# A change to a kernel

A Trainium2 kernel in raw Bass. Each change is traced through the code before it is run; then its result is given, and at the end why.

## The inputs

From the reference program:

~~~python
D_MODEL = 1024
BATCH = 1
SEQ = 512
DEPTH = 2
N_MIXERS = 2
N_A_LAYERS = (DEPTH + N_MIXERS - 1) // N_MIXERS
N_B_LAYERS = DEPTH // N_MIXERS
SSM_EXPAND = 2
D_INNER = SSM_EXPAND * D_MODEL
HEAD_DIM = 64
N_HEADS = D_INNER // HEAD_DIM
N_GROUPS = 4
HEADS_PER_GROUP = N_HEADS // N_GROUPS
D_STATE = 128
SSM_CONV = 4
CONV_DIM = D_INNER + 2 * N_GROUPS * D_STATE
D_IN_PROJ = 2 * D_INNER + 2 * N_GROUPS * D_STATE + N_HEADS
CHUNK = 128
DT_MIN = 0.001
DT_MAX = 0.1
CONV_KERNEL = 31
D_FF = -(-8 * D_MODEL // (3 * 256)) * 256
EPS = 1e-5
DEPTH_2 = 1
A_Q_HEADS = 8
A_KV_HEADS = 2
A_GROUP = A_Q_HEADS // A_KV_HEADS
WINDOW = 128
BLOCK = 128
B_HEADS = 4
B_VDIM = 2 * HEAD_DIM
A_WIDTH = A_Q_HEADS * HEAD_DIM
B_WIDTH = B_HEADS * B_VDIM
D_FF_2 = 256 * ((8 * D_MODEL // 3 + 255) // 256)
ROPE_THETA = 10000.0
EPS_2 = 1e-6
N_MOD = 9
NEG = -1e30
IN_COLS = sum(SPLIT_SIZES)
SPLIT_POINTS = tuple(int(v) for v in np.cumsum(SPLIT_SIZES)[:-1])
_drawn_inputs = setup_inputs
def setup_inputs(seed=0):
    out = dict(first_inputs(seed))
    for name, value in second_inputs(seed + 1).items():
        if name != "x":
            out[name + "_2"] = value
    return out
def setup_inputs(seed=0):
    import zlib
    import numpy as np
    out = dict(_drawn_inputs(seed))
    spreads = {}
    factors = {'cv_norm': 2.712,
     'cv_b_pw1': 6.397,
     'cv_dw_b': 3.545,
     'cv_ln_b': 6.996,
     'cv_b_pw2': 4.243,
     'b_mod_2': 3.29,
     'norm_ffn1_2': 8.0,
     'norm_mix_2': 8.0,
     'qn_a_2': 8.0,
     'kn_a_2': 22.417,
     'sink_a_2': 8.0,
     'qn_b_2': 8.0,
     'kn_b_2': 8.0,
     'lam_q1_2': 64.0,
     'lam_k1_2': 64.0,
     'lam_q2_2': 8.0,
     'lam_k2_2': 8.0,
     'subln_b_2': 64.0,
     'norm_ffn2_2': 24.181}
    for name, (base, spread) in spreads.items():
        noise = np.random.default_rng([zlib.crc32(name.encode()), seed]).standard_normal(out[name].shape)
        drawn = base * np.exp(spread * noise) if base else spread * noise
        out[name] = __import__('jax').numpy.asarray(drawn.astype(out[name].dtype))
    for name, factor in factors.items():
        out[name] = (out[name] * factor).astype(out[name].dtype)
    return out
~~~

## The kernel

This version passes the check below. Parts that the changes do not touch are left out, as marked.

~~~python
from contextlib import ExitStack
import numpy as np
import concourse.bass as bass
from concourse import mybir
F32 = mybir.dt.float32
F32R = mybir.dt.float32r
I32 = mybir.dt.int32
ACT = mybir.ActivationFunctionType
ALU = mybir.AluOpType
AX = mybir.AxisListType
MUL, ADD, SUB, MAX, MIN = ALU.mult, ALU.add, ALU.subtract, ALU.max, ALU.min
P = 128
T = 512
# ... lines 14 to 18 left out
NX = 16
K = 31
# ... lines 21 to 148 left out
    def at(self, *key):
        if self.known is None:
            return None, 0
        name, n = self.known[key]
        return self.sems[name], n
# ... lines 154 to 171 left out
    def wait_ge(self, sem, value):
        if value > 0 and value > self.passed.get(id(sem), 0):
            self.passed[id(sem)] = value
            self.e.wait_ge(sem, value)
def build(nc, dram, steps):
    at, noted = steps.at, steps.noted
    stream = []
    with ExitStack() as ctx:
# ... lines 180 to 184 left out
        XH = sb("XH", [P, NX, T], F32R)
        XL = sb("XL", [P, NX, T], F32R)
# ... lines 187 to 202 left out
        s_pe, s_act, s_dve, s_pool = sem("s_pe"), sem("s_act"), sem("s_dve"), sem("s_pool")
# ... lines 204 to 213 left out
        tmp = [tmpm[:, i, :] for i in range(4)]
# ... lines 215 to 224 left out
        def ps(*key):
            return banks[noted("bank", *key)][:, :]
        def cols(a, j):
            return a[:, j:j + 1]
# ... lines 229 to 250 left out
        tokv = alloc(3 * P).rearrange("p (k c n) -> p k c n", k=3, c=4)
        eT = alloc(P).rearrange("p (c n) -> p c n", c=4)
        smallv = alloc(8)
        sel_f = alloc(32)
        place[0] = 0
        ff_t = [alloc(T) for _ in range(4)]
        mod_ring = [alloc(P * NT) for _ in range(3)]
        silu_t = alloc(P * NT)
        crow = arena[:, NA - P * NT:NA]
        place[0] = 0
        W = K - 1 + T + 2
        xp = [alloc(W) for _ in range(NT)]
        cv = [alloc(T) for _ in range(NT)]
        cgl = [alloc(T) for _ in range(3)]
# ... lines 265 to 270 stand in the diff
        ka, va = alloc(T), alloc(T)
        qkb = [[alloc(T) for _ in range(3)] for _ in range(2)]
        sa = [alloc(T) for _ in range(NT)]
        aT = alloc(4 * T)
        tx = [alloc(T) for _ in range(3)]
        gb = tx[0:2] + qa + qkb[0][0:2]
        eB = [alloc(T) for _ in range(2)]
        eA = [alloc(3 * P), acc0, tmp[3]]
        cs = arena[:, NA - 2 * T:NA].rearrange("p (k n) -> p k n", k=2)
        cos, sin = cs[:, 0, :], cs[:, 1, :]
        mixc = arena[:, NA - 2 * T - NM:NA - 2 * T]
        assert place[0] <= NA - 2 * T - NM
        blk, rot, maskA = mixc[:, 0:2], mixc[:, 2:130], vec[:, 0:384]
# ... lines 284 to 293 left out
        for hd in range(4):
            DST |= {(n, hd): qkb[hd % 2][i] for i, n in enumerate("qkv")}
        hcw, hcb, lam = der[:, 0:96], der[:, 96:120], der[:, 120:124]
        hb, hg, hlb = der[:, 0:8], der[:, 8:16], der[:, 16:24]
# ... lines 298 to 329 left out
        SQ = {x: k for k, x in enumerate(SQ_LIST)}
# ... lines 331 to 360 left out
        def pe_program(e):
# ... lines 362 to 389 left out
            def linear(keys, tiles, slots, ready, of, between=None, eager=False):
                bs = [bank(k, o) for k, o in zip(keys, of if isinstance(of, list) else [of] * len(keys))]
                for i, x in enumerate(slots):
                    if between:
                        between(i)
                    if eager and i == 0:
                        first = [weights(t[0]) for t in tiles]
                        w.wait_ge(*at("xhi", *ready(0)[1:]))
                        for b, (wh, wl, c, ends) in zip(bs, first):
                            e.matmul(b, wl, XH[:, x, :], start=True, stop=False)
                            e.matmul(b, wh, XH[:, x, :], start=False, stop=False)
                        w.wait_ge(*at(*ready(0)))
                        for b, (wh, wl, c, ends) in zip(bs, first):
                            p = e.matmul(b, wh, XL[:, x, :], start=False, stop=False)
                            if ends:
                                p.then_inc(*did(("used", c)))
                        continue
                    for key, b, t in zip(keys, bs, tiles):
                        wh, wl, c, ends = weights(t[i])
                        w.wait_ge(*at(*ready(i)))
                        e.matmul(b, wh, XH[:, x, :], start=i == 0, stop=False)
                        e.matmul(b, wh, XL[:, x, :], start=False, stop=False)
                        p = e.matmul(b, wl, XH[:, x, :], start=False, stop=i == len(slots) - 1)
                        marks = [("used", c)] if ends else []
                        if i == len(slots) - 1:
                            marks.append(("sum", *key))
                            steps.note(("chunk", *key), c)
                        if marks:
                            p.then_inc(*did(*marks))
# ... lines 419 to 427 left out
            def sum_of(s, of, second=False):
# ... lines 429 to 436 left out
                token_sums(b, tmp[3], one, False, True).then_inc(*did(("sum", s, "f")))
                if second:
                    w.wait_ge(*at("sq2", s, 7))
                    token_sums(b2, tmp[1], one, False, True).then_inc(*did(("sum", s, "f2")))
# ... lines 441 to 559 left out
            def ffn(n):
                gate, up, down = ffn_tiles(n)
# ... lines 562 to 569 left out
                linear([("gate", n, 0), ("up", n, 0), ("gate", n, 1), ("up", n, 1)], [gate(0), up(0), gate(1), up(1)], X8,
# ... lines 571 to 579 left out
                def back(g, of=ANY):
                    js = GROUPS[g]
                    for m in range(NT):
                        linear([("down", n, g, m)], [[down(j, m) for j in js]], [8 + 4 * (g % 2) + i for i in range(len(js))],
                               lambda i: ("x", "a", n, js[i]), of)
                for g, js in enumerate(GROUPS):
                    for j in js:
                        if j >= 2:
                            linear([("gate", n, j)], [gate(j)], X8, x_at, ANY)
                            linear([("up", n, j)], [up(j)], X8, x_at, ANY)
# ... lines 590 to 605 left out
            def conformer():
# ... lines 607 to 610 left out
                halves = (slice(0, 64), slice(64, 128))
                def taps(i, k0, k1):
                    if k0 == 0:
                        a = {3: 0, 4: 2, 5: 4, 6: 0, 7: 2}[i]
                        tap_banks[i] = bank(("tap", i, 0), (a,)), bank(("tap", i, 1), (a + 1,))
                    a0 = by_pe.index(i) * W
                    w.wait_ge(*at("xp_lo", i))
                    for k in range(k0, k1, 2):
                        wh, wl, c, ends = weights(("taps", 0, i, k))
                        last = k == TAPS[i] - 2
                        for n, (d, x) in enumerate(((wh, fh), (wh, fl), (wl, fh))):
                            for r, b in zip(halves, tap_banks[i]):
                                p = e.matmul(b, d[r, :], x[r, a0 + k + 1:a0 + k + 1 + T], start=k + n == 0, stop=last and n == 2)
                        if ends or last:
                            p.then_inc(*did(*([("used", c)] if ends else []), *([("sum", "tap", i)] if last else [])))
                CB, XB = (0, 1, 2, 3, 4), (5, 6, 7)
                tap_banks = {}
                linear([("pw", 0, 8), ("pw", 0, 0), ("pw", 0, 9), ("pw", 0, 1)], [pw1(8), pw1(0), pw1(9), pw1(1)], X8, x_at,
# ... lines 629 to 632 left out
                for i in range(2, NT):
                    linear([("pw", 0, 8 + i)], [pw1(8 + i)], X8, x_at, CB)
                    linear([("pw", 0, i)], [pw1(i)], X8, x_at, XB if i < IN_PSUM else CB)
                def mean_of_first(i):
                    w.wait_ge(*at("cv", i))
                    p = token_sums(mean0, cv[i], one, i == LN_ORDER[0], i == LN_ORDER[3])
                    if i == LN_ORDER[3]:
                        p.then_inc(*did(("sum", "mean", 0)))
                def mean_of(i):
                    w.wait_ge(*at("cen", i))
                    p = token_sums(mean, cv[i], one, i == LN_ORDER[4], i == LN_ORDER[7])
                    if i == LN_ORDER[7]:
                        p.then_inc(*did(("sum", "mean", 1)))
                def squares_of(i):
                    w.wait_ge(*at("csq", i))
                    token_sums(var, tmp[LN_ORDER.index(i) % 4], one, i == LN_ORDER[0], i == LN_ORDER[7]).then_inc(
# ... lines 649 to 653 left out
                for k, i in enumerate((0, 1, 3, 4)):
# ... lines 655 to 663 left out
                for k, i in enumerate((0, 1, 3, 4)):
# ... lines 665 to 669 left out
                    mean_of(i)
                    squares_of(i)
                w.wait_ge(*at("mean", 1))
                spread(("mw", 1), small("mean", 1), (0,))
                w.wait_ge(*at("var"))
                bank(("t", 0), (1,))
                bank(("t", 1), (7,))
                spread(("vw", 0), small("var"), (2,))
                def y_at(i):
                    return "x", "cv", i
                def pw2(m):
                    return column("cv_w_pw2", 0, m)
                B2 = (3, 4, 5, 6)
# ... lines 683 to 689 stand in the diff
                def x_at(i):
                    return "x", "n1", i
                sum_of("s5", ANY)
                w.wait_ge(*at("rstd", "s5"))
                spread(("s5", "w"), small("s5"), ANY)
                w.wait_ge(s_mix, 32)
                def tiles(n, i):
                    c = {"ka": 4, "va": 5, "q": 6, "k": 10, "v": 14, "ga": 18, "gb": 26}
                    return two(i) if n == "qa" else column("w_in_2", 0, c[n] + i)
                linear([("ka", 0), ("va", 0), ("qa", 0), ("qa", 1)],
                       [tiles("ka", 0), tiles("va", 0), tiles("qa", 0), tiles("qa", 1)], X8, x_at, ANY)
                def turning(n, i):
                    b = bank(("rot", n, i), ANY)
                    w.wait_ge(*at("xs", n, i))
                    e.matmul(b, rot, X_AT[n, i], start=True, stop=True).then_inc(*did(("sum", "rot", n, i)))
                for what, n, i in mixer_order():
                    if what == "l" and n == "ba":
                        linear([("ba", i)], [[("w_branch_a_2", 0, ((64 * k, 64), (64 * (k + 4), 64)), ((i * P, P),))
                                              for k in range(4)]], [8, 9, 10, 11], lambda k: ("x", "oa", k), ANY)
                    elif what == "l":
                        linear([(n, i)], [tiles(n, i)], X8, x_at, ANY)
                    elif what in ("k1", "q1"):
                        b = bank(("tf", n, i), ANY)
                        w.wait_ge(*at("sqr", n, i))
                        token_sums(b, tmp[SQ[n, i] % 2], blk, True, True).then_inc(*did(("sum", "tf", n, i)))
# ... lines 715 to 724 left out
                    elif what == "sA":
                        hd, qb = n, i
                        t, half = hd % 4, slice(64 * (hd // 4), 64 * (hd // 4) + 64)
# ... lines 728 to 751 left out
                    elif what == "sB":
# ... lines 753 to 756 left out
                        for t in range(2):
                            half = slice(64 * t, 64 * t + 64)
# ... lines 759 to 778 left out
                for m in range(NT):
                    linear([("bb", m)], [[wt("w_branch_b_2", 0, k, m) for k in range(4)]], [12, 13, 14, 15],
                           lambda k: ("x", "ob", k), ANY)
                bank(("acc", "s6"), ANY)
                for m in range(NT):
                    linear([("wo", m)], [column("w_out_2", 0, m)], X8, lambda i: ("x", "m", i), ANY)
# ... lines 785 to 791 left out
        def act_program(e):
# ... lines 793 to 796 left out
            def round_weights(*key, ahead=AHEAD):
                while rounded[0] <= min(noted("chunk", *key) + ahead, CHUNKS - 1):
                    c = rounded[0]
                    rounded[0] += 1
                    if hi_on_act(c):
# ... lines 802 to 804 left out
                        A(WH[:, c % NSPL, :], raw[:, c % NRAW, :], ACT.Copy).then_inc(*did(("hi", c)))
            def sum_squares(s, m):
                v, gain, j = SUMS[s]
                w.wait_ge(*h_at(v, m))
                if gain:
                    if m == 0 and BEFORE[s]:
                        w.wait_ge(*at(*BEFORE[s]))
                    A(XH[:, m, :], h[:, m, :], ACT.Copy, scale=V(gain, j + m)).then_inc(*did(("xhi", s, m)))
                if m == 0:
                    A(ps("acc", s) if s != "s0" else acc0, h[:, m, :], ACT.Square).then_inc(*did(("sq", s, m)))
                else:
                    if m > 2:
                        w.wait_ge(*at("acc", s, m - 2))
                    A(tmp[2 + m % 2], h[:, m, :], ACT.Square).then_inc(*did(("sq", s, m)))
                if s == "s4":
# ... lines 820 to 822 left out
                    A(ps("acc2", s) if m == 0 else tmp[m % 2], h[:, m, :], ACT.Square, scale=g).then_inc(*did(("sq2", s, m)))
            def root(key, out, of, eps, scale):
                w.wait_ge(*at("sum", *of))
                A(out, ps(*of)[:, 0:out.shape[1]], ACT.Sqrt, bias=eps_col(eps), scale=scale).then_inc(*did(("sd", *key), ("free", *of)))
            def widen(out, of, key):
                w.wait_ge(*at("sum", *of))
                A(out, ps(*of), ACT.Copy).then_inc(*did(key, ("free", *of)))
            def sqrt_table():
                A(junk, eps_col(EPS), ACT.Sqrt)
            def mamba():
                w.wait_ge(*at("junk"))
                A(junk, junkm[:, 1:2], ACT.Sqrt)
                for m in range(NT):
                    if m == 0:
                        w.wait_ge(s_first, 16)
                        A(WH[:, 0, 0:T], raw[:, 0, 0:T], ACT.Copy).then_inc(*did(("hi", 0, "half")))
                        w.wait_ge(s_gain, 16)
                    elif m == 1:
                        w.wait_ge(s_raw[0], 16)
                        A(WH[:, 0, T:CT * P], raw[:, 0, T:CT * P], ACT.Copy).then_inc(*did(("hi", 0)))
                    elif m % 2 == 0:
                        c = m // 2
                        w.wait_ge(s_raw[c % NRAW], 16 * (c // NRAW + 1))
                        A(WH[:, c, :], raw[:, c % NRAW, :], ACT.Copy).then_inc(*did(("hi", c)))
# ... lines 847 to 862 left out
                def conv(m, n):
# ... lines 864 to 868 left out
                    A(acc, ps("u", m), ACT.Identity, bias=cols(hcb, m), scale=cols(hcw, 72 + m)).then_inc(*did(("ca", m)))
                    due.append((m, acc))
                def gate():
                    while due:
                        m, acc = due.pop()
                        w.wait_ge(*at("cd", m))
                        A(ps("u", m), acc, ACT.Tanh).then_inc(*did(("ct", m)))
                done = 0
                def head(n):
# ... lines 878 to 887 left out
                    A(D, D, ACT.Exp, scale=-1.0).then_inc(*did(("eD", n)))
# ... lines 889 to 896 left out
                for steps.now, (what, g, i) in placed(0, mamba_order()):
# ... lines 898 to 905 left out
                    elif what == "z":
# ... lines 907 to 909 left out
                        A(ps("z", m), zs[i], ACT.Tanh, scale=0.5).then_inc(*did(("zt", m)))
                    elif what == "o":
                        round_weights("o", g, i)
                    elif what == "dt":
                        w.wait_ge(*at("acs"))
                        A(dt_s, acs, ACT.Exp, bias=acs[:, P - 1:P], scale=-1.0).then_inc(*did(("eacs",)))
# ... lines 916 to 918 left out
                    elif what == "dec":
                        w.wait_ge(*at("sum", "dec", 0))
                        A(tokv.rearrange("p k c n -> p (k c n)"), ps("dec", 0)[:, 0:3 * P], ACT.Copy).then_inc(
# ... lines 922 to 924 left out
                    elif what == "A":
# ... lines 926 to 928 left out
                        A(Btok, ps("Bt", g)[:, 0:3 * P], ACT.Copy).then_inc(*did(("Bt", g), ("free", "Bt", g)))
                    elif what == "D":
# ... lines 931 to 933 left out
                        A(Ist[:, 0, :], ps("S", g, 0), ACT.Copy).then_inc(*did(("I", g, 0), ("free", "S", g, 0)))
# ... lines 935 to 946 left out
                    elif what == "I":
                        if g >= 2:
                            w.wait_ge(*at("sum", "o", g - 2, 7))
                        for j in range(4):
                            w.wait_ge(*at("gn", g, j))
                            A(XH[:, 8 + 4 * par + j, :], zs[j], ACT.Copy).then_inc(*did(("xhi", "g", 4 * g + j)))
# ... lines 953 to 958 left out
            def ffn(n):
# ... lines 960 to 964 left out
                if n < 2:
# ... lines 966 to 971 left out
                    if n == 0:
                        w.wait_ge(s_c, 16)
                        A(silu_t, crow, ACT.Tanh, scale=0.5).then_inc(*did(("c_t",)))
# ... lines 975 to 977 left out
                def pair(g, i, j):
                    t = ff_t[j % 4]
                    w.wait_ge(*(at("fy", n, j) if n < 2 else at("sum", "gate", n, j)))
                    if j >= 4:
                        w.wait_ge(*at("fa", n, j - 4))
                    A(t, ps("gate", n, j), ACT.Tanh, scale=0.5).then_inc(*did(("ft", n, j)))
# ... lines 984 to 986 left out
                    A(XH[:, 8 + 4 * (g % 2) + i, :], ps("up", n, j), ACT.Copy).then_inc(*did(("xhi", "a", n, j)))
# ... lines 988 to 998 left out
                for g, js in enumerate(GROUPS):
                    late = []
                    for i, j in enumerate(js):
# ... lines 1002 to 1024 left out
            def final_norm():
                w.wait_ge(*at("sum", "s4", "f"))
                v1, v = small("s4")[:, 0:4], small("s4b")[:, 0:4]
                A(v1, ps("s4", "f")[:, 0:4], ACT.Sqrt, bias=eps_col(EPS), scale=1.0 / (P * NT)).then_inc(*did(("sd", "s4")))
                w.wait_ge(*at("s4v"))
                A(v, v, ACT.Sqrt, bias=cst[:, COFF["eps"] + 2:COFF["eps"] + 3], scale=1.0 / (P * NT)).then_inc(*did(("sd", "s4b")))
                spread_rows(2, ("s4", "w2"))
                widen(rs[0], ("s4", "w"), ("r", "s4"))
            def spread_rows(n, of):
                o = {1: 24, 2: 0, 3: 48}[n]
                bias = modv[:, o:o + 8]
                w.wait_ge(*at("mods", o // NT))
                for j in range(NT):
                    w.wait_ge(*at("nrm", n, j))
                    A(XH[:, j, :], tmp[j % 2], ACT.Identity, bias=cols(bias, j)).then_inc(*did(("xhi", f"n{n}", j)))
# ... lines 1040 to 1053 left out
            def conformer():
# ... lines 1055 to 1058 left out
                def square(i):
# ... lines 1060 to 1063 left out
                    A(tmp[k % 4], cv[i], ACT.Square).then_inc(*did(("csq", i)))
                for i in range(NT):
# ... lines 1066 to 1069 left out
                    A(g, g, ACT.Tanh, bias=cols(hb, i), scale=0.5).then_inc(*did())
                    w.wait_ge(s_act, did.n)
                    A(g, g, ACT.Identity, bias=half_col, scale=0.5).then_inc(*did(("cgt", i)))
                    if TAPS[i]:
# ... lines 1074 to 1076 left out
                        A(fh[:, a0:a0 + K - 1 + T], xp[i][:, 0:K - 1 + T], ACT.Copy).then_inc(*did(("xp_hi", i)))
                        A(cv[i], xp[i][:, K - 1:K - 1 + T], ACT.Identity, bias=V("dw_b", i),
                          scale=V("dw_w", 8 * (K - 1) + i)).then_inc(*did(("cv0", i)))
# ... lines 1080 to 1082 left out
                w.wait_ge(*at("varv"))
                v = small("var")[:, 0:4]
                A(v, v, ACT.Sqrt, bias=eps_col(EPS), scale=1.0 / (P * NT)).then_inc(*did(("sd", "var")))
                A(junk, eps_col(EPS), ACT.Tanh)
                round_weights("p2", 0, ahead=0)
                def gate(i):
                    w.wait_ge(*at("cn", i))
                    if i >= 2:
                        w.wait_ge(*at("cy", i - 2))
                    A(ps("t", i % 2), cv[i], ACT.Tanh, bias=cols(hlb, i), scale=cols(hg, i)).then_inc(*did(("cyt", i)))
                def linear_part(i):
                    A(tmp[i % 4], cv[i], ACT.Identity, bias=cols(hlb, i), scale=cols(hg, i)).then_inc(*did(("zi", i)))
                def high(i):
# ... lines 1096 to 1103 stand in the diff
                    if i + 1 < NT:
                        gate(i + 1)
                    high(i)
                    if i + 1 < NT:
                        linear_part(i + 1)
                sqrt_table()
                for m in range(NT):
                    round_weights("p2", m)
                    sum_squares("s3", m)
            def mixer():
                root(("s5",), small("s5")[:, 0:4], ("s5", "f"), EPS2, 1.0 / (P * NT))
                spread_rows(1, ("s5", "w"))
                w.wait_ge(s_mix, 32)
# ... lines 1117 to 1119 left out
                def copy_in(n, i, scale=None):
# ... lines 1121 to 1125 left out
                    out = A(X_AT[n, i], ps(n, i), ACT.Copy, **({} if scale is None else {"scale": scale}))
                    out.then_inc(*did(("xs", n, i), *((("free", n, i),) if n in ("v", "va") else ())))
                def squares_in(n, i):
# ... lines 1129 to 1131 left out
                    A(tmp[k % 2], ps(n, i), ACT.Square).then_inc(*did(("sqr", n, i)))
                for steps.now, (what, n, i) in placed(5, mixer_order()):
                    if what == "l":
                        round_weights(n, i)
                        if n in ("ga", "gb"):
# ... lines 1137 to 1149 left out
                            A(dst, ps(n, i), ACT.Tanh, scale=0.5).then_inc(*did(("gt", n, i), ("free", n, i)))
# ... lines 1151 to 1157 left out
                    elif what == "v1":
# ... lines 1159 to 1161 left out
                        A(DST[n, i], ps("vt", n, i), ACT.Copy).then_inc(*did(("y", n, i), ("free", "vt", n, i)))
                    elif what == "sA":
# ... lines 1164 to 1168 left out
                        A(eA[u % 3][:, 0:m], eA[u % 3][:, 0:m], ACT.Exp, bias=v[:, 1:2], scale=f, accum_out=v[:, 2:3])
                        A(v[:, 3:4], V("sink", hd), ACT.Exp, bias=v[:, 1:2]).then_inc(*did(("xA", hd, qb)))
                    elif what == "vA":
# ... lines 1172 to 1177 left out
                        A(rs[u % 2][:, 0:m], ps("vA", hd, qb)[:, 0:m], ACT.Copy).then_inc(*did(("pT", hd, qb), ("free", "vA", hd, qb)))
                    elif what == "oA":
                        w.wait_ge(*at("pA", n + 4, 3))
                        w.wait_ge(*at("sum", "down", 2, len(GROUPS) - 1, NT - 1))
                        A(XH[:, 8 + n, :], ps("OA", n), ACT.Copy).then_inc(*did(("xhi", "oa", n)))
                    elif what == "sB":
# ... lines 1184 to 1186 left out
                        for t in range(2):
# ... lines 1188 to 1191 left out
                            A(eB[t], ps("sB", hd, qb, t), ACT.Exp, bias=v[:, t:t + 1], scale=f[:, t:t + 1],
                              accum_out=v[:, 2 + t:3 + t]).then_inc(*did(("xB", hd, qb, t), ("free", "sB", hd, qb, t)))
                    elif what == "tB":
# ... lines 1195 to 1198 left out
                        A(aT.rearrange("p (k q) -> p k q", k=4)[:, :, qb * P:(qb + 1) * P], blocks4(ps("tB", hd, qb)),
                          ACT.Copy).then_inc(*did(("aT", hd, qb), ("free", "tB", hd, qb)))
                    elif what == "pB":
# ... lines 1202 to 1204 left out
                        A(tmp[2], ps("OB", n), ACT.Copy)
# ... lines 1206 to 1209 left out
                    elif what == "mB":
                        w.wait_ge(*at("on", n))
                        A(XH[:, 12 + n, :], tmp[2], ACT.Copy).then_inc(*did(("xhi", "ob", n)))
                for m in range(NT):
# ... lines 1214 to 1217 left out
                    A(XH[:, m, :], sa[m], ACT.Copy).then_inc(*did(("xhi", "m", m)))
# ... lines 1219 to 1230 left out
        def dve_program(e):
            w = Waits(e)
            did = steps.counter("dve")
            TT, TS = e.tensor_tensor, e.tensor_scalar
            def STT(out, a, s, b, op0, op1):
                return e.scalar_tensor_tensor(out=out, in0=a, scalar=s, in1=b, op0=op0, op1=op1)
            def own():
                w.wait_ge(s_dve, did.n)
            def low(slot, src, key, hi=None, free=()):
                w.wait_ge(*at("xhi", *key))
                TT(XL[:, slot, :], src, XH[:, slot, :].bitcast(F32), SUB).then_inc(*did(("x", *key), *free))
            def sum_squares(s, m):
                v, gain, j = SUMS[s]
                if gain:
                    w.wait_ge(*at("xhi", s, m))
                    w.wait_ge(*h_at(v, m))
                    STT(XL[:, m, :], h[:, m, :], V(gain, j + m), XH[:, m, :].bitcast(F32), MUL, SUB).then_inc(*did(("x", s, m)))
                if 1 <= m < NT - 1:
# ... lines 1249 to 1252 left out
                    if s == "s0":
                        TT(acc0, acc0, tmp[2 + m % 2], ADD).then_inc(*did(("acc", s, m)))
                    else:
# ... lines 1256 to 1258 left out
                        TT(acc0 if last else a, a, tmp[2 + m % 2], ADD).then_inc(
                            *did(("acc", s, m), *((("free", "acc", s),) if last else ())))
                    if s == "s4":
# ... lines 1262 to 1265 left out
                        TT(rs[1] if last else b, b, tmp[m % 2], ADD).then_inc(
# ... lines 1267 to 1277 left out
            def add_h(v, m, key, scale=None, bias=None):
# ... lines 1279 to 1283 left out
                if bias is not None:
                    STT(h[:, m, :], ps(*key), bias, h[:, m, :], ADD, ADD).then_inc(*marks)
                elif scale is not None:
                    STT(h[:, m, :], ps(*key), scale, h[:, m, :], MUL, ADD).then_inc(*marks)
                else:
                    TT(h[:, m, :], h[:, m, :], ps(*key), ADD).then_inc(*marks)
            def mamba():
# ... lines 1291 to 1295 left out
                for m in range(NT):
                    if m == 0:
                        w.wait_ge(*at("hi", 0, "half"))
                        TT(WL[:, 0, 0:T], raw[:, 0, 0:T], WH[:, 0, 0:T].bitcast(F32), SUB).then_inc(*did(("split", 0, "half")))
                        w.wait_ge(s_gain, 16)
                    elif m == 1:
                        w.wait_ge(*at("hi", 0))
                        TT(WL[:, 0, T:CT * P], raw[:, 0, T:CT * P], WH[:, 0, T:CT * P].bitcast(F32), SUB).then_inc(*did(("split", 0)))
                    elif m % 2 == 0:
                        c = m // 2
                        w.wait_ge(*at("hi", c))
                        TT(WL[:, c, :], raw[:, c % NRAW, :], WH[:, c, :].bitcast(F32), SUB).then_inc(*did(("split", c)))
# ... lines 1308 to 1311 left out
                TS(hcb, Vs("conv_b", 0, 24), 0.5, None, MUL).then_inc(*did(("half",)))
# ... lines 1313 to 1320 left out
                TS(dt_v, dt_v, V("dt_bias"), None, ADD).then_inc(*did())
                own()
                STT(dt_u, dt_v, -1.0, dt_v, MUL, MIN).then_inc(*did(("dec_u",)))
                def decays():
                    w.wait_ge(*at("exp_u"))
                    TS(dt_s, dt_u, 2.0, None, ADD).then_inc(*did())
# ... lines 1327 to 1333 left out
                    TS(dt_q, dt_s2, 1.0 / 17, None, MUL).then_inc(*did())
                    for k in (15, 13, 11, 9, 7, 5, 3):
                        own()
                        STT(dt_q, dt_q, 1.0 / k, dt_s2, ADD, MUL).then_inc(*did())
                    own()
                    STT(dt_q, dt_q, 1.0, dt_s, ADD, MUL).then_inc(*did())
                    TS(dt_dt, dt_v, 0.0, None, MAX).then_inc(*did())
                    own()
                    STT(dt_dt, dt_q, 2.0, dt_dt, MUL, ADD).then_inc(*did())
                    w.wait_ge(*at("exp_a"))
                    TS(smallv[:, 1:2], smallv[:, 0:1], -1.0, None, MUL).then_inc(*did())
                    own()
                    TS(dt_v, dt_dt, smallv[:, 1:2], None, MUL).then_inc(*did())
# ... lines 1347 to 1349 left out
                    TS(dt_dg, ident, acs[:, P - 1:P], None, MUL).then_inc(*did(("dg",)))
# ... lines 1351 to 1363 left out
                def gates():
                    if due["u"]:
# ... lines 1366 to 1375 left out
                        STT(dst, ps("u", m), 1.0, tmp[n % 2], ADD, MUL).then_inc(*did(("uv", m), ("free", "u", m)))
# ... lines 1377 to 1461 left out
                            TT(Ist[:, c, :], Ist[:, c, :], ps("S", g, c), ADD).then_inc(*did(("I", g, c), ("free", "S", g, c)))
# ... lines 1463 to 1494 left out
            def spread_rows(n, of, gain, v):
                o = {1: 24, 2: 0, 3: 48}[n]
                bias = modv[:, o:o + 8]
                w.wait_ge(*at("gain_f"))
                w.wait_ge(*at("sum", *of))
                for j in range(NT + 1):
                    if j < NT:
# ... lines 1502 to 1504 left out
                        STT(tmp[j % 2], h[:, j, :], cols(gain, j), ps(*of), MUL, MUL).then_inc(
                            *did(("nrm", n, j), *((("free", *of),) if j == NT - 1 else ())))
                    if j:
                        i = j - 1
                        w.wait_ge(*at("xhi", f"n{n}", i))
                        STT(XL[:, i, :], tmp[i % 2], cols(bias, i), XH[:, i, :].bitcast(F32), ADD, SUB).then_inc(
# ... lines 1511 to 1520 left out
            def ffn(n):
                if n == 0:
                    w.wait_ge(*at("c_t"))
                    STT(crow, silu_t, 1.0, crow, ADD, MUL).then_inc(*did())
                    own()
                    TS(crow, crow, 0.5, None, MUL).then_inc(*did())
# ... lines 1527 to 1538 left out
                def pair(g, i, j):
                    t, y, u = ff_t[j % 4], ps("gate", n, j), ps("up", n, j)
                    steps.now = steps.now[0], 20 * g + i + 1
                    w.wait_ge(*at("sum", "gate", n, j))
# ... lines 1543 to 1545 left out
                    STT(t, t, 1.0, y, ADD, MUL).then_inc(*did(("free", "gate", n, j)))
                    w.wait_ge(*at("sum", "up", n, j))
                    if n < 2:
                        STT(u, u, 0.5, r, MUL, MUL).then_inc(*did())
# ... lines 1550 to 1552 left out
                    else:
                        STT(u, t, 0.5, u, MUL, MUL).then_inc(*did(("fa", n, j)))
# ... lines 1555 to 1565 left out
                scale = None if n < 2 else gains[(None, None, 0, 2)[n]][1]
                def back(g, s=None):
                    last_sums(v0 + g, s, 20 * g + 25, lambda m: ("down", n, g, m),
                              scale=lambda m: None if scale is None else cols(scale, m))
# ... lines 1570 to 1582 left out
            def gains_of():
                for i in range(9):
                    w.wait_ge(*at("mods", i))
                for n, (name, sc, g, half) in enumerate((("norm_ffn1", 1, 2, 0.5), ("norm_mix", 4, 5, 1.0), ("norm_ffn2", 7, 8, 0.5))):
                    a, b = gains[n]
                    STT(a, modv[:, 8 * sc:8 * sc + 8], 1.0, Vs(name, 0, 8), ADD, MUL)
                    TS(b, modv[:, 8 * g:8 * g + 8], half, None, MUL).then_inc(*did(("gains", n)))
                w.wait_ge(*at("gains", 2))
                TT(gain_f, gains[0][0], Vs("final_norm", 0, 8), MUL).then_inc(*did(("gain_f",)))
            def final_norm():
                v1, v2 = small("s4")[:, 0:4], small("s4b")[:, 0:4]
                w.wait_ge(*at("sd", "s4"))
                TS(v2, ps("s4", "f")[:, 0:4], EPS2, None, MUL).then_inc(*did(("free", "s4", "f")))
# ... lines 1596 to 1602 left out
            def stream_normed():
                w.wait_ge(*at("r", "s4"))
                for j in range(NT):
                    STT(h[:, j, :], h[:, j, :], V("final_norm", j), rs[0], MUL, MUL).then_inc(*did(("h", 18, j)))
            def tables(k):
                if k == 1:
# ... lines 1609 to 1611 left out
                    TS(t_pos, t_pos, cst[:, COFF["invf"]:COFF["invf"] + 1], None, MUL).then_inc(*did())
                if k in (1, 2):
# ... lines 1614 to 1618 left out
                    TS(t_n, t_pos, 1.0 / (2 * np.pi), 0.25 * (1 - i), MUL, ADD).then_inc(*did())
                    own()
                    TS(t_n, t_n, big, big, ADD, SUB).then_inc(*did())
                    own()
                    STT(r, t_n, -c1, t_pos, MUL, ADD).then_inc(*did())
                    own()
                    STT(r, t_n, -c2, r, MUL, ADD).then_inc(*did())
                    own()
                    STT(r, t_n, -c3, r, MUL, ADD).then_inc(*did())
                    own()
                    if i == 0:
                        TS(r, r, np.pi / 2, None, ADD).then_inc(*did())
                        own()
                    TS(r, r, 3.1415925, -3.1415925, MIN, MAX).then_inc(*did(("ang", i)))
                if k == 3:
# ... lines 1634 to 1642 left out
                    TT(lam[:, 2:3], lam[:, 0:1], lam[:, 1:2], SUB).then_inc(*did())
                    own()
                    TS(lam[:, 3:4], lam[:, 2:3], 0.8 - 0.6, -1.0, ADD, MUL).then_inc(*did(("lam",)))
            def conformer():
# ... lines 1647 to 1656 left out
                def chain(i):
# ... lines 1658 to 1662 left out
                    else:
                        TS(cv[i], x, V("dw_w", 8 * (K - 1) + i), V("dw_b", i), MUL, ADD).then_inc(*did())
                        n = did.n
                        yield
                    for k in range(TAPS[i], K - 1):
                        w.wait_ge(s_dve, n)
                        late = K - 1 - k
                        d = STT(cv[i][:, late:T], x[:, 0:T - late], V("dw_w", 8 * k + i), cv[i][:, late:T], MUL, ADD)
                        d.then_inc(*did(*((("cv", i), ("free", "pw", 0, i)) if k == K - 2 and i < IN_PSUM else ())))
                        n = did.n
                        yield
                def joined(i):
                    w.wait_ge(*at("cv0", i))
                    own()
                    w.wait_ge(*at("sum", "tap", i))
                    n = did.n
                    rows = (slice(0, 64), slice(64, 128))
                    for half, r in enumerate(rows):
                        TT(cv[i][r, :], ps("tap", i, half)[r, :], cv[i][r, :], ADD).then_inc(*did())
                        yield
                    for half, r in enumerate(rows):
                        w.wait_ge(s_dve, n + 1 + half)
                        TT(cv[i][r, 1:T], ps("tap", i, half)[rows[1 - half], 0:T - 1], cv[i][r, 1:T], ADD).then_inc(
                            *did(("free", "tap", i, half), *((("cv", i),) if half else ())))
# ... lines 1687 to 1700 left out
                for i in range(NT):
# ... lines 1702 to 1710 left out
                    if TAPS[i]:
                        STT(xp[i][:, K - 1:K - 1 + T], y, V("b_pw1", i), g, ADD, MUL).then_inc(
                            *did(("glu", i), ("free", "pw", 0, i)))
                    else:
                        STT(y, y, V("b_pw1", i), g, ADD, MUL).then_inc(*did(("glu", i)))
                    more((0, 7, 9, 1, 1, 1, 1, 1)[i])
                    if TAPS[i]:
# ... lines 1718 to 1720 left out
                        TT(fl[:, a0:a0 + n], xp[i][:, 0:n], fh[:, a0:a0 + n].bitcast(F32), SUB).then_inc(*did(("xp_lo", i)))
                        more(8)
                HALF, N = NT // 2, P * NT
                def centre(i):
                    w.wait_ge(*at("cv", i))
                    TT(cv[i], cv[i], ps("mw", 0), SUB).then_inc(*did(("cen", i), *((("free", "mw", 0),) if i == NT - 1 else ())))
# ... lines 1727 to 1737 left out
                TS(v, ps("mean", 0)[:, 0:4], 1.0 / (P * HALF), None, MUL).then_inc(*did(("mean", 0), ("free", "mean", 0)))
# ... lines 1739 to 1751 left out
                TS(m, ps("mean", 1)[:, 0:4], 1.0 / N, None, MUL).then_inc(*did(("mean", 1), ("free", "mean", 1)))
                own()
                STT(v, m, -float(N), m, MUL, MUL).then_inc(*did())
# ... lines 1755 to 1757 left out
                w.wait_ge(*at("sd", "var"))
                e.reciprocal(v, v).then_inc(*did(("var",)))
                def less_mean(i):
                    w.wait_ge(*at("sum", "mw", 1))
                    w.wait_ge(*at("csq", i))
                    TT(cv[i], cv[i], ps("mw", 1), SUB).then_inc(*did(("cl", i), *((("free", "mw", 1),) if i == NT - 1 else ())))
                def scaled(i):
                    w.wait_ge(*at("sum", "vw", 0))
                    w.wait_ge(*at("cl", i))
                    TT(cv[i], cv[i], ps("vw", 0), MUL).then_inc(*did(("cn", i), *((("free", "vw", 0),) if i == NT - 1 else ())))
                def gated(i):
                    w.wait_ge(*at("cyt", i))
                    w.wait_ge(*at("zi", i))
# ... lines 1771 to 1783 stand in the diff
                        scaled(i + 1)
                    gated(i)
                    if i + 2 < NT:
                        less_mean(i + 2)
                    low(8 + i, cv[i], ("cv", i))
                last_sums(11, "s3", 1000, lambda m: ("p2", m), bias=lambda m: V("b_pw2", m))
            def mixer():
                invert(("s5",), small("s5")[:, 0:4])
                spread_rows(1, ("s5", "w"), gains[1][0], 24)
                w.wait_ge(s_mix, 32)
                w.wait_ge(*at("cs", 0))
                for i, (name, f) in enumerate((("qn_a", 0.125), ("kn_a", 1.0), ("qn_b", 0.125), ("kn_b", 1.0))):
                    TS(gq[:, i:i + 1], V(name), f, None, MUL)
                TS(gs, V("subln"), 1.0 - (0.8 - 0.6), None, MUL).then_inc(*did(("gq",)))
                own()
                def unturned(n, i):
# ... lines 1800 to 1802 left out
                    STT(DST[n, i], ps(n, i), gain_of(n), cos, MUL, MUL).then_inc(*did(("free", n, i)))
# ... lines 1804 to 1815 left out
                def finish(keep=0):
                    while len(late) > keep:
                        what, hd, qb = late.pop(0)
                        if what == "sA":
# ... lines 1820 to 1825 left out
                            TS(ex, ex, v[:, 5:6], None, MUL).then_inc(*did(("pr", hd, qb)))
                        else:
# ... lines 1828 to 1832 left out
                            TS(eB[0], eB[0], v[:, 4:5], None, MUL).then_inc(*did())
                            own()
                            STT(eB[0], eB[1], v[:, 1:2], eB[0], MUL, ADD).then_inc(*did(("eB", hd, qb)))
                for steps.now, (what, n, i) in placed(5, mixer_order()):
                    if what not in ("sA", "sB", "tB", "vA", "pA"):
                        finish()
                    if what == "l" and n in ("ga", "gb"):
                        dst = sa[i] if n == "ga" else gb[i]
                        w.wait_ge(*at("gt", n, i))
                        TS(dst, dst, 0.5, 0.5, MUL, ADD).then_inc(*did(("g", n, i)))
# ... lines 1843 to 1852 left out
                    elif what == "sA":
# ... lines 1854 to 1862 left out
                        e.tensor_tensor_reduce(out=ex, in0=ps("sA", hd, qb)[:, 0:m], in1=maskA[:, m0:m0 + m], scale=1.0,
# ... lines 1864 to 1866 left out
                        TS(v[:, 1:2], v[:, 0:1], f, V("sink", hd), MUL, MAX).then_inc(*did())
                        own()
                        TS(v[:, 1:2], v[:, 1:2], -1.0, None, MUL).then_inc(*did(("mA", hd, qb)))
                        late.append((what, hd, qb))
                        finish(1)
                    elif what == "oA":
                        low(8 + n, ps("OA", n), ("oa", n), free=(("free", "OA", n),))
# ... lines 1874 to 1887 left out
                    elif what == "mB":
                        w.wait_ge(*at("sum", "ow", n))
                        STT(tmp[2], tmp[2], gs, ps("ow", n), MUL, MUL).then_inc(*did(("on", n), ("free", "ow", n)))
                        low(12 + n, tmp[2], ("ob", n))
# ... lines 1892 to 1905 left out
        def pool_program(e):
            w = Waits(e)
            did = steps.counter("pool")
            for c in range(HEAD, CHUNKS):
# ... lines 1910 to 1919 left out
                e.tensor_tensor(lo, x, hi.bitcast(F32), SUB).then_inc(*did(("split", c)))
# ... lines 1921 to 1942 left out
    for t, (name, i, rows, cols) in enumerate(stream):
# ... lines 1944 to 2013 left out
~~~

## The check

Each version is built for the chip and then run in the instruction-level simulator with its race detector on. The run must end, and the outputs must be finite and agree with the reference within bounds. A version can fail by a data race, a semaphore race, a deadlock, NaN or inf, wrong values, a read of memory that it has not written, or a refusal by the build. The simulator fills memory that was never written with NaN and refuses most reads of bytes that still belong to an earlier tile.

## Change 1, to the kernel above

~~~diff
--- before.py
+++ after.py
@@ -265,6 +265,7 @@
         fh, fl = (X[:, 8:16, :].rearrange("p s n -> p (s n)") for X in (XH, XL))
         by_pe = [i for i in range(NT) if TAPS[i]]
         IN_PSUM = 3
+        TOKEN_HALVES = (slice(0, T // 2), slice(T // 2, T))
         LN_ORDER = (0, 1, 3, 4, 5, 2, 6, 7)
         place[0] = 0
         qa = [alloc(T) for _ in range(4)]
@@ -683,7 +684,7 @@
                 def acc_bank(i):
                     if i == NT - 1:
                         bank(("acc", "s3"), (0,))
-                linear([("p2", m) for m in range(4)], [pw2(m) for m in range(4)], list(range(8, 16)), y_at, B2, acc_bank)
+                linear([("p2", m) for m in range(4)], [pw2(m) for m in range(4)], list(range(8, 16)), y_at, B2, acc_bank, eager=True)
                 for m in range(4, NT):
                     linear([("p2", m)], [pw2(m)], list(range(8, 16)), y_at, B2)
             def mixer():
@@ -1096,8 +1097,13 @@
                     w.wait_ge(*at("cy", i))
                     w.wait_ge(*at("sum", "tap", 7))
                     A(XH[:, 8 + i, :], cv[i], ACT.Copy).then_inc(*did(("xhi", "cv", i)))
-                gate(0)
-                high(0)
+                for k, c in enumerate(TOKEN_HALVES):
+                    w.wait_ge(*at("cnh", k))
+                    A(ps("t", k)[:, c], cv[0][:, c], ACT.Tanh, bias=cols(hlb, 0), scale=cols(hg, 0)).then_inc(*did(("cyth", k)))
+                w.wait_ge(*at("sum", "tap", 7))
+                for k, c in enumerate(TOKEN_HALVES):
+                    w.wait_ge(*at("cyh", k))
+                    A(XH[:, 8, c], cv[0][:, c], ACT.Copy).then_inc(*did(("xhih", k), *((("xhi", "cv", 0),) if k else ())))
                 gate(1)
                 linear_part(1)
                 for i in range(1, NT):
@@ -1771,13 +1777,23 @@
                     STT(cv[i], ps("t", i % 2), 1.0, tmp[i % 4], ADD, MUL).then_inc(
                         *did(("cy", i), *((("free", "t", i % 2),) if i >= NT - 2 else ())))
                 less_mean(0)
-                scaled(0)
+                w.wait_ge(*at("sum", "vw", 0))
                 own()
-                TS(tmp[0], cv[0], cols(hg, 0), cols(hlb, 0), MUL, ADD).then_inc(*did(("zi", 0)))
+                for k, c in enumerate(TOKEN_HALVES):
+                    TT(cv[0][:, c], cv[0][:, c], ps("vw", 0)[:, c], MUL).then_inc(*did(("cnh", k)))
+                for k, c in enumerate(TOKEN_HALVES):
+                    w.wait_ge(*at("cnh", k))
+                    TS(tmp[0][:, c], cv[0][:, c], cols(hg, 0), cols(hlb, 0), MUL, ADD).then_inc(*did(("zih", k)))
+                for k, c in enumerate(TOKEN_HALVES):
+                    w.wait_ge(*at("cyth", k))
+                    w.wait_ge(*at("zih", k))
+                    STT(cv[0][:, c], ps("t", k)[:, c], 1.0, tmp[0][:, c], ADD, MUL).then_inc(
+                        *did(("cyh", k), *((("cy", 0),) if k else ())))
+                for k, c in enumerate(TOKEN_HALVES):
+                    w.wait_ge(*at("xhih", k))
+                    TT(XL[:, 8, c], cv[0][:, c], XH[:, 8, c].bitcast(F32), SUB).then_inc(*did(*((("x", "cv", 0),) if k else ())))
                 less_mean(1)
-                gated(0)
                 scaled(1)
-                low(8, cv[0], ("cv", 0))
                 less_mean(2)
                 for i in range(1, NT):
                     if i + 1 < NT:
~~~

### Trace

1. The hunks in order.
- `TOKEN_HALVES`: column slices 0:256 and 256:512.
- PE: the first `p2` `linear` gets `eager=True`; slots 8..15 of `XH`/`XL`, banks from `B2`, marks `("xhi","cv",0)` and `("x","cv",0)`.
- ACT: `gate(0)` and `high(0)` become two Tanh halves into `ps("t", k)[:, c]` and two Copy halves into `XH[:, 8, c]`; marks `cyth`, `xhih`.
- DVE: `scaled(0)`, the `zi` scaling, `gated(0)` and `low(8, ...)` become four loops of two halves; `cv[0]`, `tmp[0]`, `XL[:, 8, c]`, banks `vw`, `t0`, `t1`; marks `cnh`, `zih`, `cyh`.

2. Banks. `("t",0)` is bank 1, `("t",1)` is bank 7, `("vw",0)` is bank 2, `("mw",1)` is bank 0, and `B2` is banks 3 to 6. The Trainium skill, "PSUM — Partial Sum Buffer", states that two engines on one bank × quadrant at once collide even at disjoint columns and even as two readers, so each bank is traced whole.

3. Bank 1. Order of accesses: ACT Tanh k=0 writes columns 0:256 after `cnh` 0. The DVE STT k=0 reads the same columns after `cyth` 0 and marks `cyh` 0. The next writer is `gate(2)`, which waits `at("cy", 0)`. Does that mark still exist? It rides on STT k=1, the DVE instruction after STT k=0. `at` turns each mark into a counter value on `s_dve`, and the value of `("cy",0)` includes the increment of STT k=0. The PSUM page gives the VectorE queue as strict FIFO. Closed by `w.wait_ge(*at("cy", i - 2))`.

4. Bank 7 now has a new early writer: ACT Tanh k=1 writes columns 256:512, and DVE STT k=1 reads them after `cyth` 1. The next writer is `gate(1)`, which writes the whole bank. With `i = 1` it skips the `cy` wait and waits only `("cn", 1)`. Can it overlap the DVE read? ACT has already passed `w.wait_ge(*at("cyh", 1))` before the second Copy, and `cyh` 1 is the increment of STT k=1. `gate(1)` comes after that wait in ACT's stream. ACT's own earlier Tanh into bank 7 is covered too, since STT k=1 waited for `cyth` 1. `("cn",1)` also comes later on DVE. Closed twice.

5. Is bank 7 free of its previous user when Tanh k=1 writes it? PE executes `bank(("t", 0), (1,))` and `bank(("t", 1), (7,))` before `spread(("vw", 0), ...)`. The chain is: bank claims, then `("sum","vw",0)`, then the DVE wait, then `cnh` 1, then ACT's wait. The body of `bank` is left out. The old first use, `gate(1)`, depended on `("sum","vw",0)` through `scaled(1)`, and the new write has that same ancestor, because `w.wait_ge(*at("sum", "vw", 0))` precedes both `cnh` instructions. What the claim guaranteed there holds here.

6. Concurrent bank use during the halves. While DVE's `cnh` 1 reads bank 2, ACT may write bank 1. While STT k=0 reads bank 1, ACT may write bank 7. These are different banks each time, and that is the effect of indexing `t` by `k`. Bank 2 is read by DVE only; its `free` mark stays in `scaled(7)`.

7. `cv[0]`, half by half.
- `less_mean(0)` writes all 512 columns and marks `("cl",0)`. The removed `scaled(0)` waited `("sum","vw",0)` and `("cl",0)`. The first wait is restated. `own()` waits `s_dve >= did.n`, which is the count of `less_mean(0)`.
- `cnh` k writes half k in place. ACT Tanh k and the DVE TS k both read it after `at("cnh", k)`.
- STT k overwrites half k after `cyth` k (ACT's read done) and `zih` k (DVE's read done).
- ACT Copy k reads it after `cyh` k. The DVE TT k reads it after `xhih` k, which follows `cyh` k.
Columns 0:256 and 256:512 are disjoint byte ranges of SBUF (0..1023 and 1024..2047 within the tile), so work on one half does not touch the other. Every read has a writer ordered before it.

8. `tmp[0]`. The TS halves write it after `own()` and `cnh`, a point no earlier than the old TS. STT k reads after `zih` k. The next writer is `linear_part(4)`, issued after `high(3)`, which waited `("cy",3)`; that DVE count is above both STTs. The write therefore follows the reads.

9. Removed marks. `("cn",0)`, `("cyt",0)` and `("zi",0)` vanish. Their printed users are `gate(i)` and `gated(i)`, now called only for i from 1. `("cy",0)`, `("xhi","cv",0)` and `("x","cv",0)` are all reissued on the k=1 instructions. The TT for k=0 calls `did()` with no mark, a form that returns a plain increment elsewhere in `dve_program`.

10. `XH[:, 8]` and `XL[:, 8]` alias `fh` and `fl`, read by the tap matmuls. ACT keeps `w.wait_ge(*at("sum", "tap", 7))` before both Copies. The `XL` halves wait `xhih` k, which lies behind that wait. The operands are the same kinds as in `high` and `low`, sliced by columns; each STT and TT has at most one PSUM tensor input.

11. The eager branch at `i = 0`, slot 8. `ready(0)` is `("x","cv",0)`, so `at("xhi", "cv", 0)` is waited first; that count on `s_act` includes both Copies. For each of four banks: `wl·XH` with `start=True`, `wh·XH`, then after `("x","cv",0)` the product `wh·XL`. These are the same three terms as the plain path. There is one `start=True` per bank, and slots 9..15 use `start=i == 0`, which is false. `stop` and `("sum","p2",m)` still come at `i == 7`. `between(0)` runs `acc_bank(0)`, which does nothing.

12. Deadlock through weights? `first = [weights(t[0]) for t in tiles]` takes four tiles before any matmul, and defers the `used` marks. Chunk 0 is `CT * P` wide with `WH[:, 0, T:CT * P]` non-empty, so a chunk holds more than four tiles and the four span at most two chunks. `stream` order is unchanged: tile 0 of m = 0..3. The body of `weights`, `NSPL` and `hi_on_act` are left out. The printed lines show a ring `c % NSPL` filled ahead by `round_weights("p2", 0, ahead=0)`, which runs before the new ACT block, so the chunks of the whole first `linear` handled by ACT are rounded by then. No printed wait forms a cycle here.

13. Deadlock across ACT and DVE. DVE issues cnh0, cnh1, zih0, zih1 without needing ACT. ACT issues cyth0, cyth1. DVE issues cyh0, cyh1. ACT waits for tap 7, which PE finished before `vw`, then issues xhih0, xhih1. DVE writes the XL halves, then `less_mean(1)` and `scaled(1)`, which gives `("cn",1)` for `gate(1)`. `less_mean(1)` needs `("csq",1)`, issued by ACT before the `var` root. The chain runs forward without a loop.

14. Weighing. No printed line yields a race, a lost mark or changed arithmetic. The riskiest new access is the pair on bank 7: the half read by STT k=1 against the full write by `gate(1)`, which has no `cy` wait. It is closed by `w.wait_ge(*at("cyh", k))` at k=1 on ACT. The residual doubt sits in the unprinted `weights` under `eager`. The forecast is a pass.

Verdict before the run: it passes the check (chance of passing: 88 in 100).

### Result

The version passed the check. It also gave the right result on a Trainium2 chip.

## Why change 1 passed

A near version failed with a data race:

~~~text
PsumBankConflict: PSUM bank conflict (core 0): DVE READ(ps1) and the earlier Activation WRITE(ps1) both use PSUM bank 1, partitions 0-31, and nothing orders them: the earlier instruction is Activation instruction #589 and engine DVE is only synchronized with Activation instructions through #588.
Prior Instruction I-13991 : ACT Activation wait:S[s_dve]>=834 out=[dt.float32@ps1_set+256:[[512, 128], [1, 256]]] in=[dt.float32@arena_set+4608:[[16408, 128], [1, 256]], dt.float32@der_set+16:[[160, 128], [1, 1]], dt.float32@der_set+8:[[160, 128], [1, 1]], 0] func=ActivationFunctionType.Tanh  update:S[s_act]++1
[cut]
~~~

From that version to this one:

~~~diff
--- before.py
+++ after.py
@@ -1100,5 +1100,5 @@
                 for k, c in enumerate(TOKEN_HALVES):
                     w.wait_ge(*at("cnh", k))
-                    A(ps("t", 0)[:, c], cv[0][:, c], ACT.Tanh, bias=cols(hlb, 0), scale=cols(hg, 0)).then_inc(*did(("cyth", k)))
+                    A(ps("t", k)[:, c], cv[0][:, c], ACT.Tanh, bias=cols(hlb, 0), scale=cols(hg, 0)).then_inc(*did(("cyth", k)))
                 w.wait_ge(*at("sum", "tap", 7))
                 for k, c in enumerate(TOKEN_HALVES):
@@ -1788,5 +1788,5 @@
                     w.wait_ge(*at("cyth", k))
                     w.wait_ge(*at("zih", k))
-                    STT(cv[0][:, c], ps("t", 0)[:, c], 1.0, tmp[0][:, c], ADD, MUL).then_inc(
+                    STT(cv[0][:, c], ps("t", k)[:, c], 1.0, tmp[0][:, c], ADD, MUL).then_inc(
                         *did(("cyh", k), *((("cy", 0),) if k else ())))
                 for k, c in enumerate(TOKEN_HALVES):
~~~

The split lets ACT and DVE work on different token halves at the same time, and both halves pass through PSUM. The deciding rule comes from the Trainium skill, "PSUM — Partial Sum Buffer": two engines may not use one bank × quadrant at once, even at disjoint columns. The message applies the same rule, so the two agree.

In the near version both halves used `ps("t", 0)`, bank 1. The message names an ACT Tanh writing `ps1_set+256`, 256 columns, which is the k=1 half. The DVE reader is cut; it is likely the k=0 STT. That STT waits `at("cyth", k)` for k=0 only, which fits "synchronized with Activation instructions through #588" against writer #589. The columns differ, the bank does not.

With `ps("t", k)` half 0 goes to bank 1 and half 1 to bank 7, by `bank(("t", 0), (1,))` and `bank(("t", 1), (7,))`. Each STT then reads a bank whose last ACT write is the one it waited for.

The next writers are ordered too: `gate(1)` follows `w.wait_ge(*at("cyh", k))` at k=1 on ACT, and `gate(2)` waits `at("cy", i - 2)`. Before the change, whole-tile `gate(0)` wrote bank 1 once and `gated(0)` waited `at("cyt", i)`. The near version on the chip: not run.

The trace in hindsight. Step 6 decided it: STT k=0 reads bank 1 while ACT may write bank 7, the effect of indexing `t` by `k`. Steps 2 to 4 gave the rule and the later writers. Step 14 ranked `gate(1)` as the riskiest access; the near version failed at the overlap of step 6 instead.



Step 5 rested on the left-out body of `bank`. Step 12 rested on the left-out `weights`, `NSPL` and `hi_on_act`; its claim about chunks "rounded by then" was a guess. Step 13 assumed the left-out order of `csq` and of the tap matmuls. The result settles that this version ran to the end and that the race detector flagged nothing.

To carry over. When a tile that passes between ScalarE and VectorE through PSUM is split into column halves so that they overlap, check for each read that every write by the other engine to the same bank × quadrant is ordered with it, not only the write to the same columns. Here a separate bank per half supplied that.
